# A change to a kernel

A Trainium2 kernel in raw Bass. Each change is traced through the code before it is run; then its result is given, and at the end why.

## The inputs

From the reference program:

~~~python
D_MODEL = 1024
BATCH = 1
SEQ = 512
DEPTH = 1
D_FF = 2816
A_WIDTH = 512
A_GROUPS = 8
A_GROUP_DIM = A_WIDTH // A_GROUPS
CHUNK = 128
B_HEADS = 8
B_QK_DIM = 64
B_V_DIM = 2 * B_QK_DIM
B_WIDTH = B_HEADS * B_V_DIM
ROPE_THETA = 500000.0
ROT_DIM = B_QK_DIM // 4
Q_BLOCK = 128
NORM_EPS = 1e-6
LN_EPS = 1e-5
COL_SIZES = (D_MODEL, D_MODEL, 2 * A_WIDTH,
             B_HEADS * 2 * B_QK_DIM, B_HEADS * 2 * B_QK_DIM, B_WIDTH)
IN_COLS = sum(COL_SIZES)
COL_SPLITS = tuple(int(c) for c in np.cumsum(COL_SIZES)[:-1])
_first_inputs = first_inputs
_narrow_inputs = first_inputs
D_SSM = 512
SSM_GROUP = 16
N_SSM_GROUPS = D_SSM // SSM_GROUP
SSM_STATE = 64
D_ATTN = D_MODEL - D_SSM
HEAD_DIM = 64
N_Q_HEADS = D_ATTN // HEAD_DIM
N_KV_HEADS = 2
Q_PER_KV = N_Q_HEADS // N_KV_HEADS
KV_DIM = N_KV_HEADS * HEAD_DIM
D_IN = D_SSM + D_ATTN + 2 * KV_DIM
WINDOW = 128
BLOCK = 128
N_BUCKETS = 32
MAX_DISTANCE = 128
CONV_WIDTH = 3
N_MOD = 6
EPS = 1e-6
NEG_INF = -1e30
def setup_inputs(seed=0):
    out = dict(first_inputs(seed))
    for name, value in second_inputs(seed + 1).items():
        if name != "x":
            out[name + "_2"] = value
    return out
def setup_inputs(seed=0):
    import zlib
    import numpy as np
    out = dict(_drawn_inputs(seed))
    spreads = {}
    factors = {'a_ln_gain': 4.415,
     'a_ln_bias': 4.485,
     'b_lambda_q1': 53.12,
     'norm1_w_2': 4.799,
     'lam_re_2': 64.0,
     'lam_im_2': 38.496,
     'log_dt_2': 45.56,
     'ssm_b_re_2': 48.976,
     'ssm_b_im_2': 52.64,
     'ssm_c_re_2': 53.52,
     'ssm_c_im_2': 51.296,
     'b_glu_2': 8.0,
     'q_norm_w_2': 8.0,
     'k_norm_w_2': 8.0,
     'sinks_2': 189.535,
     'out_norm_ssm_2': 6.604,
     'out_norm_attn_2': 6.439,
     'norm2_w_2': 4.353,
     'conv_b_2': 8.0}
    for name, (base, spread) in spreads.items():
        noise = np.random.default_rng([zlib.crc32(name.encode()), seed]).standard_normal(out[name].shape)
        drawn = base * np.exp(spread * noise) if base else spread * noise
        out[name] = jnp.asarray(drawn.astype(out[name].dtype))
    for name, factor in factors.items():
        out[name] = (out[name] * factor).astype(out[name].dtype)
    return out
~~~

## The kernel

This version passes the check below. Parts that the changes do not touch are left out, as marked.

~~~python
import math
from contextlib import ExitStack
import numpy as np
import concourse.bass as bass
from concourse import mybir
F32 = mybir.dt.float32
F32R = mybir.dt.float32r
I32 = mybir.dt.int32
ALU = mybir.AluOpType
ACT = mybir.ActivationFunctionType
AX = mybir.AxisListType
P = 128
T = 512
TB = T // P
# ... lines 15 to 17 left out
KF = FF // P
A_W = 512
A_G = 8
HEADS = 8
# ... lines 22 to 74 left out
ROW_COUNTS = tuple(max(a + n for t, a, n in ROWS.values() if t == tile) for tile in range(3))
class Steps:
    def __init__(self, engine, semaphore):
        self.engine, self.semaphore, self.n = engine, semaphore, 0
# ... lines 79 to 82 left out
def build(nc, inp, rel_onehot, out, last="ffn3"):
# ... lines 84 to 89 left out
    with ExitStack() as ctx:
# ... lines 91 to 93 left out
        def S(name):
            if name not in sems:
                sems[name] = ctx.enter_context(nc.semaphore(name))
            return sems[name]
        B = [ctx.enter_context(nc.psum_tensor(f"bank{i}", [P, T], F32)) for i in range(8)]
# ... lines 99 to 102 left out
        tmp = sb("tmp", [P, 6, T])
        rstd = sb("rstd", [P, T])
        ident = sb("ident", [P, P])
# ... lines 106 to 109 left out
        stat = sb("stat", [P, 96])
# ... lines 111 to 136 left out
        h_hi, h_lo, o_tok, yb_hi, yb_lo, rot, sc_a, sc_v, sc_p = overlay(
            2 * KD,
            (0, "h_hi", [P, KD, T], F32R), (KD, "h_lo", [P, KD, T], F32R),
            (0, "o_tok", [P, TB, D], F32), (0, "yb_hi", [P, KD, T], F32R), (KD, "yb_lo", [P, KD, T], F32R),
# ... lines 141 to 153 left out
        vg, u_g, ya_hi, ya_lo, qT, kT, vtok, ga, gb, aT, m_hi, m_lo, ln_g, ln_b, wsT, ws_in, bs, qk_raw0, qk_raw1 = overlay(
# ... lines 155 to 157 left out
            (12, "qT", [P, HEADS, T], F32), (20, "kT", [P, HEADS, T], F32), (28, "vtok", [P, TB, D], F32),
            (36, "ga", [P, KD, T], F32),
            (0, "gb", [P, KD, T], F32), (8, "aT", [P, 2, T], F32),
# ... lines 161 to 166 left out
        (u2, q2T, k2T, v2, bbT, cT, yat, b_in, bb, c_in, bd, bias, hank, k2_dup, q_sq, k_sq, pT, prob,
         z, z_hi, z_lo) = overlay(
# ... lines 169 to 173 left out
            (36, "bd", [P, NS, P], F32), (40, "bias", [P, NQ, 2 * P], F32), (28, "hank", [P, NQ, 2 * P], F32),
# ... lines 175 to 185 left out
        def sw_cols(first, u):
            return stat[:, first + 4 * (u % 2):first + 4 * (u % 2) + 4]
# ... lines 188 to 214 left out
        UNITS = [(h, i) for h in range(HEADS) for i in range(TB)]
# ... lines 216 to 296 left out
        def _(pool):
            done = Steps(pool, S("pool_done"))
            done(pool.memset(ones[:], 1.0))
            done(pool.memset(ident[:], 0.0))
            done(pool.memset(causal[:], 0.0))
            done(pool.affine_select(out=ident[:], in_=ident[:], compare_op=ALU.not_equal, fill=1.0, base=0,
# ... lines 303 to 347 left out
        def _(act):
            done = Steps(act, S("act_done"))
            def split(n, i=None):
# ... lines 351 to 360 left out
                act.copy(w_hi[i % 2][:], w_raw[i % 2][:]).then_inc(S("w_hi_done"), 1)
            def norm(name, tiles, ready, count, shift=None, hi=None, width=D):
# ... lines 363 to 370 left out
                act.activation(rstd[:], B[7][:], ACT.Sqrt, scale=1.0 / width, bias=eps_col).then_inc(S("norm_root"), 1)
                for k in range(count):
                    act.wait_ge(S("norm_h"), at + k + 1)
                    source = tmp[:, 2 + k % 4, :]
                    if shift is None:
                        act.copy(hi[:, k, :], source).then_inc(S("norm_hi"), 1)
                    else:
                        act.activation(hi[:, k, :], source, ACT.Identity, bias=shift(k)).then_inc(S("norm_hi"), 1)
            def rotations(st):
# ... lines 380 to 384 left out
                act.activation(rot_cs[:, 0, :], rot_abs[:], ACT.Sin, scale=-TWO_PI, bias=half_pi_col).then_inc(S("rot_made"), 1)
                act.wait_ge(S("rot_made"), st * 2 + 2)
                act.dma_start(rot_dram[:, bass.ds(st, 1)].rearrange("w s p t -> p (w s) t"), rot_cs[:]).then_inc(S("rot_stored"), 16)
            def swiglu(name):
                base = BASE[name]
                for start, stop, _, rots in PHASES[name]:
                    if not rots:
                        act.wait_ge(S("rot_stored"), 16 * (BESIDE_AT[name] + BESIDE_STEPS + 1))
                    with act.Fori(start, stop) as i:
# ... lines 394 to 401 left out
                        for t in range(2):
                            act.wait_ge(S("hid"), i * 2 + (HID[name] + t + 3))
                            act.copy(hid_hi[:, bass.ds(i * 2 + t, 1), :], tmp[:, 2 + t:3 + t, :]).then_inc(S("hid_hi"), 1)
# ... lines 405 to 446 left out
            for half in range(2):
                own = slice(64 * half, 64 * half + 64)
                act.activation(s5[own, 2, :], log_dt[own, half::2], ACT.Exp).then_inc(S("prep_a"), 1)
            act.wait_ge(S("prep_v"), 1)
            act.activation(small[:, 10:12], small[:, 8:10], ACT.Exp).then_inc(S("prep_a"), 1)
            act.wait_ge(S("prep_v"), 2)
            act.activation(s5[:, 3, :], s5[:, 15, :], ACT.Exp).then_inc(S("prep_a"), 1)
            act.wait_ge(S("prep_v"), 3)
            for angle, sine, cosine in ((s5[:, 4, :], s5[:, 6, :], s5[:, 7, :]), (ang[:, 0], sin_t[:], cos_t[:])):
                act.activation(sine, angle, ACT.Sin).then_inc(S("prep_a"), 1)
                done(act.activation(cosine, angle, ACT.Abs))
                act.activation(cosine, cosine, ACT.Sin, scale=-1.0, bias=half_pi_col).then_inc(S("prep_a"), 1)
# ... lines 459 to 461 left out
            if "mixer" in stages:
# ... lines 463 to 469 left out
                norm("nm", x, lambda eng, k: wait_x(eng, "ffn1", k), KD)
                def tokens(name, evacuate):
                    n = PART[name][0]
                    split(n + 2)
                    for b in range(TB):
                        if b == TB - 1:
                            split(n + 3)
                        act.wait_ge(S("pe_done"), used(n + 1, b + 1))
                        evacuate(b)
                def features(name, evacuate):
                    n, panels, _ = PART[name]
                    for i in range(panels):
                        for t in range(2):
                            if t == 1:
                                split(n + i + 2)
                            act.wait_ge(S("pe_done"), used(n + i, 2 * t + 2))
                            evacuate(2 * i + t)
                tokens("v_gm", lambda b: act.activation(vg[:, b, :], B[b][:], ACT.Gelu).then_inc(S("v_gm_out"), 1))
                features("u_gm", lambda t: act.activation(u_g[:, t, :], bank_of(t)[:], ACT.Gelu).then_inc(S("u_gm_out"), 1))
                act.wait_ge(S("ln_var"), 1)
                act.activation(stat[:, 40:44], stat[:, 36:40], ACT.Sqrt, bias=ln_eps_col).then_inc(S("ln_root"), 1)
                def turned(j):
                    dst = (qT, kT)[j // 2]
                    for f in range(4):
                        act.wait_ge(S("qk_t"), 4 * j + f + 1)
                        act.copy(dst[:, 4 * (j % 2) + f, :], B[4 + f % 2][:]).then_inc(S("qk_t_out"), 1)
                for j in range(4):
                    raw = qk_raw[j % 2]
                    if j >= 2:
                        act.wait_ge(S("qk_t"), 4 * (j - 1))
                    tokens(f"qk{j}", lambda b: act.copy(raw[:, b, :], B[b][:]).then_inc(S(f"qk{j}_out"), 1))
                    act.wait_ge(S(f"qk{j}_out"), TB)
                    if j:
                        act.wait_ge(S("qk_done"), j)
                    act.activation(tmp[:, 0:4, :], raw[:], ACT.Square).then_inc(S("qk_sq"), 1)
                    act.wait_ge(S("qk_ssq"), j + 1)
                    act.activation(stat[:, 0:32], stat[:, 0:32], ACT.Sqrt, scale=1.0 / QK, bias=eps_col).then_inc(S("qk_root"), 1)
                    if j == 1:
                        for f in range(2):
                            act.wait_ge(S("ws_t"), f + 1)
                            act.copy(wsT[:, 4 * f:4 * f + 4, :], B[6 + f][:].rearrange("p (g t) -> p g t", g=4)).then_inc(S("ws_t_out"), 1)
                        for f in range(4):
                            act.wait_ge(S("ya_h"), 2 * f + 2)
                            act.copy(ya_hi[:, f, :], tmp[:, 4 + f % 2, :]).then_inc(S("ya_hi_out"), 1)
                    if j:
                        turned(j - 1)
                for g in range(2):
                    if g == 0:
                        act.wait_ge(S("ya_h"), 8)
                    tokens(f"v{g}", lambda b: act.copy(vtok[:, b, g * T:(g + 1) * T], B[b][:]).then_inc(S(f"v{g}_out"), 1))
                    if g == 0:
                        turned(3)
                features("g_a", lambda t: act.activation(ga[:, t, :], bank_of(t)[:], ACT.Sigmoid).then_inc(S("g_a_out"), 1))
                for i in range(2):
                    split(PART["a_proj"][0] + i + 2)
                features("g_b", lambda t: act.activation(gb[:, t, :], bank_of(t)[:], ACT.Sigmoid).then_inc(S("g_b_out"), 1))
                def soft(u):
                    h, i = UNITS[u]
# ... lines 528 to 557 stand in the diff
                    act.wait_ge(S("yb_h"), h + 1)
                    act.copy(yb_hi[:, h, :], tmp[:, h % 4, :]).then_inc(S("yb_hi_out"), 1)
                def parts(name, evacuate=None):
                    n, panels, outs = PART[name]
                    for i in range(panels):
                        split(n + i + 2)
                        if evacuate:
                            for t in range(outs // panels):
                                evacuate(i * outs // panels + t)
                def m_hi_out(t):
                    act.wait_ge(S("m_h"), t + 1)
                    act.copy(m_hi[:, t, :], tmp[:, t % 4, :]).then_inc(S("m_hi_out"), 1)
                parts("b_proj", m_hi_out)
                parts("w_out")
            if "ffn2" in stages:
                norm("n2", x, lambda eng, k: wait_x(eng, "mixer", k), KD)
                swiglu("ffn2")
                down("ffn2")
            if "mix2" in stages:
                s5_b = [inp[f"ssm_b_{part}_2"].rearrange("o (s two) n h -> (two n) (o s) h", two=2) for part in ("re", "im")]
                wait_x(act, "ffn2", KD - 1)
                for i in range(2):
                    act.dma_start(b_in[:, i], s5_b[i]).then_inc(S("s5_landed"), 16)
                    c_v = inp[f"ssm_c_{('re', 'im')[i]}_2"].rearrange("o (c g) h n -> (g h) (o c) n", c=4)
                    for twice in range(2):
                        act.dma_start(c_in[:, i, :, twice, :], c_v).then_inc(S("s5_landed"), 16)
                act.wait_ge(S("band_stored"), 16)
                act.dma_start(hank[:], bass.AP(band_dram, 0, [[1, P], [BAND, NQ], [1, 2 * P]])).then_inc(S("hank_landed"), 16)
                act.wait_ge(S("mod_made"), 2)
                norm("p1", x, lambda eng, k: wait_x(eng, "ffn2", k), KD, shift=lambda k: mod[:, k:k + 1])
                n = PART["u2"][0]
                for i in range(2):
                    for t in range(2):
                        if t == 1:
                            split(n + i + 2)
                        act.wait_ge(S("pe_done"), used(n + i, 2 * t + 2))
                        act.copy(u2[:, 2 * i + t, :], bank_of(2 * i + t)[:]).then_inc(S("u2_out"), 1)
                for g in range(4):
                    act.wait_ge(S("bias_flipped"), g + 1)
                    act.copy(bias[:, 2 * g:2 * g + 2, :], B[4 + g][:].rearrange("p (h k) -> p h k", h=2)).then_inc(S("bias_out"), 1)
                for g in range(8):
                    act.wait_ge(S("bb_t"), g + 1)
                    act.copy(bbT[:, g // 4, 4 * (g % 4):4 * (g % 4) + 4, :],
                             B[4 + g % 2][:].rearrange("p (s c) -> p s c", s=4)).then_inc(S("bb_t_out"), 1)
                n = PART["q2"][0]
                split(n + 2)
                for b in range(TB):
                    if b == TB - 1:
                        split(n + 3)
                    act.wait_ge(S("pe_done"), used(n + 1, b + 1))
                    act.copy(q2_raw[:, b, :], B[b][:]).then_inc(S("q2_out"), 1)
                act.wait_ge(S("q2_out"), TB)
                act.activation(q_sq[:], q2_raw[:], ACT.Square).then_inc(S("qk2_sq"), 1)
                n = PART["kv2"][0]
                for b in range(TB):
                    act.wait_ge(S("pe_done"), used(n, b + 1))
                    act.copy(k2_raw[:, b, :], B[b][:, 0:NKV * QK]).then_inc(S("k2_out"), 1)
                    for twice in range(2):
                        act.copy(v2[:, b, :, twice, :], B[b][:, NKV * QK:2 * NKV * QK].rearrange("p (n d) -> p n d", n=NKV)).then_inc(S("v2_out"), 1)
# ... lines 617 to 620 left out
                act.activation(stat[:, 0:40], stat[:, 0:40], ACT.Sqrt, scale=1.0 / QK, bias=eps_col).then_inc(S("qk2_root"), 1)
                for f in range(6):
                    act.wait_ge(S("qk2_t"), f + 1)
                    dst = q2T[:, f, :] if f < 4 else k2T[:, f - 4, :]
                    act.copy(dst, B[4 + f % 2][:]).then_inc(S("qk2_t_out"), 1)
                def sw_exp(u):
# ... lines 627 to 629 left out
                    for h in range(4):
                        p = prob[:, u % 2, h, lo:]
                        act.activation(p, p, ACT.Exp, bias=sw_cols(48, u)[:, h:h + 1], accum_out=sw_cols(56, u)[:, h:h + 1]).then_inc(S("sw_exp"), 1)
                    act.activation(sw_cols(64, u), sw_cols(64, u), ACT.Exp).then_inc(S("sw_exp"), 1)
                def sw_turned(u):
                    if u >= 2:
                        act.wait_ge(S("sw_pv"), u - 1)
                    for i, kb in enumerate(SW_BLOCKS[u]):
                        act.wait_ge(S("sw_t"), SW_BEFORE[u] + i + 1)
                        act.copy(pT[:, u % 2, kb, :], B[5 + kb][:]).then_inc(S("sw_t_out"), 1)
                def sw_out(u):
# ... lines 641 to 643 left out
                    for half in range(2):
                        rows_of = slice(64 * half, 64 * half + 64)
                        act.copy(yat[rows_of, 2 * n:2 * n + 2, b * P:(b + 1) * P], o[rows_of, :, half, :]).then_inc(S("sw_out"), 1)
# ... lines 647 to 655 left out
                for t in range(4):
                    act.wait_ge(S("z_out"), t + 1)
                    act.copy(z_hi[:, t, :], z[:, t, :]).then_inc(S("z_hi_out"), 1)
                n = PART["glu"][0]
                split(n + 2)
                for t in range(4):
                    act.wait_ge(S("pe_done"), used(n, t + 1))
                    act.activation(tmp[:, 4 + t % 2, :] if t < 2 else tmp[:, t, :], bank_of(t)[:], ACT.Sigmoid, bias=col("b_glu_2", t)).then_inc(S("glu_gate"), 1)
# ... lines 664 to 667 left out
            if "ffn3" in stages:
                norm("p2", x, lambda eng, k: wait_x(eng, "mix2", k), KD, shift=lambda k: mod[:, 24 + k:25 + k])
                base = BASE["ffn3"]
                with act.Fori(0, GU_STEPS) as i:
                    for half in range(2):
                        split(i * 2 + (base + 2 + half), base + half)
                        for t in range(2):
                            act.wait_ge(S("pe_done"), i * 8 + (4 * base + 4 * half + 2 * t + 2))
                            act.wait_ge(S("hid"), i * 2 + (HID["ffn3"] + t + 1))
                            act.activation(tmp[:, 2 * half + t, :], B[2 * half + t][:], ACT.Identity,
                                           scale=col_at("conv_w_2:2", i * 2, KF * half + t),
                                           bias=col_at("conv_b_2", i * 2, KF * half + t)).then_inc(S("ffn3_own"), 1)
# ... lines 680 to 682 left out
                    for t in range(2):
                        act.wait_ge(S("hid"), i * 2 + (HID["ffn3"] + t + 3))
                        act.copy(hid_hi[:, bass.ds(i * 2 + t, 1), :], tmp[:, 4 + t:5 + t, :]).then_inc(S("hid_hi"), 1)
                down("ffn3")
            for b in range(TB):
                act.wait_ge(S("out_t"), 2 * b + 2)
                act.copy(x_in[:, b, T:D], B[4 + (2 * b + 1) % 4][:]).then_inc(S("out_turned1"), 1)
        @block.vector
        def _(dve):
# ... lines 692 to 700 left out
            def norm(name, tiles, count, gain, shift=None, hi=None, lo=None):
# ... lines 702 to 704 left out
                done(dve.reciprocal(rstd[:], rstd[:]))
# ... lines 706 to 813 left out
            for i in range(2):
                done(dve.tensor_tensor(lam_in[:, 2 * i, :], lam_in[:, 2 * i, :], lam_in[:, 2 * i + 1, :], ALU.mult))
                ins = dve.tensor_reduce(small[:, 8 + i:9 + i], lam_in[:, 2 * i, :], AX.X, ALU.add)
# ... lines 817 to 841 left out
            posf = stat[:, 0:TB]
# ... lines 843 to 858 left out
            done(dve.reciprocal(tv, tv))
# ... lines 860 to 869 left out
            if "mixer" in stages:
# ... lines 871 to 882 left out
                dve.tensor_copy(stat[:, 36:40], tmp[:, 5, 1:2 * TB:2]).then_inc(S("ln_var"), 1)
                part_splits("u_gm")
                dve.wait_ge(S("ln_root"), 1)
                done(dve.reciprocal(stat[:, 40:44], stat[:, 40:44]))
                dve.wait_ge(S("ln_landed"), 32)
                for b in range(TB):
                    done(dve.tensor_scalar(vg[:, b, :], vg[:, b, :], tmp[:, 5, 2 * b:2 * b + 1], stat[:, 40 + b:41 + b],
                                           ALU.subtract, ALU.mult))
                    done(dve.tensor_tensor(vg[:, b, :], vg[:, b, :], ln_g[:], ALU.mult))
                    dve.tensor_tensor(vg[:, b, :], vg[:, b, :], ln_b[:], ALU.add).then_inc(S("ln_out"), 1)
                def heads(j):
                    raw = qk_raw[j % 2][:].rearrange("p b (h d) -> p (b h) d", d=QK)
                    n = TB * HEADS
                    dve.wait_ge(S("qk_sq"), j + 1)
                    dve.tensor_reduce(stat[:, 0:n], tmp[:, 0:4, :].rearrange("p b (h d) -> p (b h) d", d=QK), AX.X, ALU.add).then_inc(S("qk_ssq"), 1)
                    dve.wait_ge(S("qk_root"), j + 1)
                    done(dve.reciprocal(stat[:, 0:n], stat[:, 0:n]))
                    done(dve.tensor_tensor(raw, raw, spread(stat[:, 0:n], [P, n, QK]), ALU.mult))
                    done(dve.tensor_tensor(raw, raw, gains[:, j // 2:j // 2 + 1, :].to_broadcast([P, n, QK]), ALU.mult))
                    raw4 = qk_raw[j % 2][:].rearrange("p b (h d) -> p b h d", d=QK)
                    r1, r2 = raw4[:, :, :, 0:ROT], raw4[:, :, :, ROT:2 * ROT]
                    shape = [P, TB, HEADS, ROT]
                    cos_b, sin_b = (a[:].unsqueeze(2).to_broadcast(shape) for a in (cos_t, sin_t))
                    t = [tmp[:, 0, 256 * (i % 2):256 * (i % 2) + 256] if i < 2 else tmp[:, 1, 256 * (i % 2):256 * (i % 2) + 256] for i in range(4)]
                    t = [a.rearrange("p (b h d) -> p b h d", b=TB, h=HEADS) for a in t]
                    dve.wait_ge(S("qk_ssq"), j + 1)
                    done(dve.tensor_tensor(t[0], r1, cos_b, ALU.mult))
                    done(dve.tensor_tensor(t[1], r2, sin_b, ALU.mult))
                    done(dve.tensor_tensor(t[2], r2, cos_b, ALU.mult))
                    done(dve.tensor_tensor(t[3], r1, sin_b, ALU.mult))
                    done(dve.tensor_tensor(r1, t[0], t[1], ALU.subtract))
                    dve.tensor_tensor(r2, t[2], t[3], ALU.add).then_inc(S("qk_done"), 1)
                def gmlp():
                    dve.wait_ge(S("bs_landed"), 32)
                    dve.wait_ge(S("u_gm_out"), 4)
                    for f in range(4):
                        y = tmp[:, 4 + f % 2, :]
                        dve.wait_ge(S("f_done"), f + 1)
                        dve.tensor_tensor(y.rearrange("p (c t) -> p c t", c=TB), B[6 + f % 2][:].rearrange("p (c t) -> p c t", c=TB),
                                          bs[:, f:f + 1, :].to_broadcast([P, TB, P]), ALU.add).then_inc(S("ya_h"), 1)
                        dve.wait_ge(S("ya_h"), 2 * f + 1)
                        dve.tensor_tensor(y, y, u_g[:, f, :], ALU.mult).then_inc(S("ya_h"), 1)
                        dve.wait_ge(S("ya_hi_out"), f + 1)
                        dve.tensor_tensor(ya_lo[:, f, :], y, ya_hi[:, f, :].bitcast(F32), ALU.subtract).then_inc(S("ya_split"), 1)
                for j in range(4):
                    part_splits(f"qk{j}")
                    heads(j)
                    if j == 1:
                        gmlp()
                part_splits("v0")
                part_splits("v1")
                part_splits("g_a")
                n = PART["a_proj"][0]
                for i in range(2):
                    for t in range(4):
                        dve.wait_ge(S("pe_done"), used(n + i, t + 1))
                        g = ga[:, 4 * i + t, :]
                        dve.wait_ge(S("g_a_out"), 4 * i + t + 1)
                        dve.tensor_tensor(g, g, bank_of(t)[:], ALU.mult).then_inc(S("a_proj_out"), 1)
                    split(n + i + 2)
# ... lines 943 to 959 stand in the diff
                    a = tmp[:, 4 + s, :keys]
                    dve.tensor_scalar(a, tmp[:, 2 * s, :keys], r[:, 0:1], None, ALU.mult).then_inc(S("at_a"), 1)
# ... lines 962 to 971 stand in the diff
                    o = o_tok[:, i, :].rearrange("p (h d) -> p h d", h=HEADS)
                    dve.tensor_tensor(o, o, spread(stat[:, 16 + i * HEADS:16 + (i + 1) * HEADS], [P, HEADS, P]), ALU.mult).then_inc(S("o_scaled"), 1)
                dve.wait_ge(S("yb_t"), HEADS)
                for h in range(HEADS + 1):
                    if h < HEADS:
                        if h >= 4:
                            dve.wait_ge(S("yb_split"), h - 3)
                        dve.tensor_scalar(tmp[:, h % 4, :], B[h][:], col("b_subln", 0), 1.0 - LAM_INIT, ALU.mult, ALU.mult).then_inc(S("yb_h"), 1)
                    if h:
                        dve.wait_ge(S("yb_hi_out"), h)
                        dve.tensor_tensor(yb_lo[:, h - 1, :], tmp[:, (h - 1) % 4, :], yb_hi[:, h - 1, :].bitcast(F32), ALU.subtract).then_inc(S("yb_split"), 1)
                n, panels, _ = PART["b_proj"]
                for i in range(panels):
                    for t in range(2 * i, 2 * i + 2):
                        y = tmp[:, t % 4, :]
                        dve.wait_ge(S("pe_done"), used(n + i, 2 * (t % 2) + 2))
                        if t >= 4:
                            dve.wait_ge(S("m_split"), t - 3)
                        dve.tensor_tensor(y, gb[:, t, :], bank_of(t)[:], ALU.mult).then_inc(S("b_proj_out"), 1)
                        dve.wait_ge(S("b_proj_out"), t + 1)
                        dve.tensor_tensor(y, y, ga[:, t, :], ALU.add).then_inc(S("m_h"), 1)
                    split(n + i + 2)
                    for t in range(2 * i, 2 * i + 2):
                        dve.wait_ge(S("m_hi_out"), t + 1)
                        dve.tensor_tensor(m_lo[:, t, :], tmp[:, t % 4, :], m_hi[:, t, :].bitcast(F32), ALU.subtract).then_inc(S("m_split"), 1)
                n, panels, _ = PART["w_out"]
                for i in range(panels):
                    for t in range(2 * i, 2 * i + 2):
                        dve.wait_ge(S("pe_done"), used(n + i, 2 * (t % 2) + 2))
                        dve.tensor_tensor(x[:, t, :], x[:, t, :], bank_of(t)[:], ALU.add).then_inc(S("mixer_x"), 1)
                    split(n + i + 2)
            if "ffn2" in stages:
                norm("n2", x, KD, lambda k: col("ffn2_norm", k))
                swiglu("ffn2")
                down("ffn2", lambda j, t: 0.5)
            if "mix2" in stages:
                dve.wait_ge(S("mod_made"), 2)
                for i, name in enumerate(("norm1_w_2", "norm2_w_2")):
                    at = 8 + 24 * i
                    done(dve.scalar_tensor_tensor(gain2[:, i, :], mod[:, at:at + 8], 1.0, cols(name), ALU.add, ALU.mult))
                norm("p1", x, KD, lambda k: gain2[:, 0, k:k + 1], lambda k: mod[:, k:k + 1])
                n, panels, _ = PART["u2"]
                for i in range(panels):
                    split(n + i + 2)
                dve.wait_ge(S("s5_landed"), 96)
                shape = [P, NS, SG]
                f_re_b, f_im_b = (s5[:, row, :].unsqueeze(2).to_broadcast(shape) for row in (11, 12))
                t = [tmp[:, 4, 256 * i:256 * i + 256].rearrange("p (s h) -> p s h", s=NS) for i in range(2)]
                for part, (first, second, op) in enumerate(((0, 1, ALU.subtract), (1, 0, ALU.add))):
                    done(dve.tensor_tensor(t[0], b_in[:, first], f_re_b, ALU.mult))
                    done(dve.tensor_tensor(t[1], b_in[:, second], f_im_b, ALU.mult))
                    done(dve.tensor_tensor(bb[:, part], t[0], t[1], op))
                for part in range(2):
                    if part:
                        dve.wait_ge(S("bb_t"), 4)
                    done(dve.memset(bd[:], 0.0))
                    for s4 in range(4):
# ... lines 1029 to 1045 left out
                dve.tensor_reduce(stat[:, 0:32], q_sq[:].rearrange("p b (h d) -> p (b h) d", d=QK), AX.X, ALU.add).then_inc(S("qk2_ssq"), 1)
                dve.wait_ge(S("qk2_sq"), 2)
                dve.tensor_reduce(stat[:, 32:40], k_sq[:].rearrange("p b (h d) -> p (b h) d", d=QK), AX.X, ALU.add).then_inc(S("qk2_ssq"), 1)
                split(PART["kv2"][0] + 2)
                dve.wait_ge(S("qk2_root"), 1)
                done(dve.reciprocal(stat[:, 0:40], stat[:, 0:40]))
                q_v = q2_raw[:].rearrange("p b (h d) -> p (b h) d", d=QK)
                k_v = k2_raw[:].rearrange("p b (h d) -> p (b h) d", d=QK)
                done(dve.tensor_tensor(q_v, q_v, spread(stat[:, 0:32], [P, 32, QK]), ALU.mult))
                dve.tensor_tensor(q_v, q_v, gains[:, 2:3, :].to_broadcast([P, 32, QK]), ALU.mult).then_inc(S("qk2_made"), 1)
                done(dve.tensor_tensor(k_v, k_v, spread(stat[:, 32:40], [P, 8, QK]), ALU.mult))
# ... lines 1057 to 1059 left out
                def sw_max(u):
# ... lines 1061 to 1067 left out
                    for odd in range(2):
                        first = 4 * n + odd
                        dve.wait_ge(S("sw_s"), 2 * u + odd + 1)
                        dve.tensor_tensor(p[:, odd:odd + 3:2, lo:], B[5 + odd][:].rearrange("p (h k) -> p h k", h=2)[:, :, lo:],
                                          bias[:, first:first + 3:2, lo:], ALU.add).then_inc(S("sw_read"), 1)
                    sinks = sink[:, 4 * n:4 * n + 4]
                    dve.wait_ge(S("sw_read"), 2 * u + 2)
                    done(dve.tensor_reduce(sw_cols(72, u), p[:, :, lo:], AX.X, ALU.max))
# ... lines 1076 to 1078 left out
                def sw_scale(u):
# ... lines 1080 to 1083 left out
                    done(dve.reciprocal(sw_cols(80, u), sw_cols(80, u)))
# ... lines 1085 to 1167 left out
        def _(pe):
            def products(out_ap, terms, first=True, last=True):
                for i, (stationary, moving) in enumerate(terms):
                    mm = pe.matmul(out_ap, stationary, moving, start=first and i == 0, stop=last and i == len(terms) - 1)
                return mm
# ... lines 1173 to 1189 left out
            def stream(out_ap, terms, total, first=True, last=True):
                for i, (stationary, moving) in enumerate(terms):
                    mm = pe.matmul(out_ap, stationary, moving, start=first and i == 0, stop=last and i == total - 1)
                return mm
# ... lines 1194 to 1199 left out
            def gate_up(name, h_name, free):
                base = BASE[name]
                for start, stop, mods, _ in PHASES.get(name, ((0, GU_STEPS, False, False),)):
                    with pe.Fori(start, stop) as i:
# ... lines 1204 to 1209 left out
                        if mods:
                            pe.wait_ge(S("mod_step"), i * KD + (KD * (BESIDE_AT[name] + 1) + MOD_SLOTS))
                            for s4 in range(4):
                                mm = pe.matmul(B[6][:, bass.ds(i * 4 + s4, 1)], mod_acc[:, s4 * P:(s4 + 1) * P], ones[:, 0:1], start=True, stop=True)
                            mm.then_inc(S("mod_acc_free"), 1)
            def down(name):
# ... lines 1216 to 1220 left out
                with pe.Fori(0, 2) as j:
                    for c in range(8):
# ... lines 1223 to 1227 left out
                        for t in range(2):
                            terms = feature_terms(base + c, kn, PC, t * P, hid_hi, hid_lo, None, k0)
                            mm = stream(B[c // 4 * 2 + t][:], terms, 3 * kn, c % 4 == 0, c % 4 == 3)
                            if c % 4 == 3:
                                mm.then_inc(S("pe_done"), 2)
                        if c % 4 < 3:
                            mm.then_inc(S("pe_done"), 4)
            pe.sem_inc(S("mod_acc_free"), 1)
            pe.wait_ge(S("pool_done"), 5)
            for k in range(KD):
# ... lines 1238 to 1240 left out
                for b in range(TB):
                    mm = pe.transpose(B[4 + k % 4][:, b * P:(b + 1) * P], x_in[:, b, k * P:(k + 1) * P], ident[:])
                mm.then_inc(S("x_t"), 1)
                if k == 3:
                    pe.wait_ge(S("rows_landed"), 16 * len(ROWS))
                    for tile in range(3):
                        n = ROW_COUNTS[tile]
                        pe.transpose(B[0][:, tile * P:tile * P + n], rows[0:n, tile, :], ident[0:n, 0:n]).then_inc(S("rows_t"), 1)
# ... lines 1249 to 1262 left out
            if "mixer" in stages:
# ... lines 1264 to 1270 left out
                def tokens(name, before, first=False):
                    n = PART[name][0]
                    for half in range(2):
                        pe.wait_ge(S("w_split"), n + half + 1)
                        for b in range(TB):
                            if half == 0 and before:
                                pe.wait_ge(S(before[0]), before[1] - 3 + b)
                            mm = stream(B[b][:], token_terms(n + half, 4, T, b, h_hi, h_lo,
                                                             (lambda i: pe.wait_ge(S("norm_split"), NORM["nm"] + 4 * half + i + 1)) if first and b == 0 else None, 4 * half),
                                        12, half == 0, half == 1)
                            if half:
                                mm.then_inc(S("pe_done"), 1)
                        if half == 0:
                            mm.then_inc(S("pe_done"), 4)
                def features(name, evac, before, hi, lo, wait=None):
                    n, panels, outs = PART[name]
                    for t in range(outs):
                        i, per = divmod(t, outs // panels)
                        if per == 0:
                            pe.wait_ge(S("w_split"), n + i + 1)
                        if t >= 4:
                            pe.wait_ge(S(evac), t - 3)
                        elif before:
                            pe.wait_ge(S(before[0]), before[1] - 3 + t)
                        k, c = (4, T) if outs // panels == 4 else (KD, PC)
                        stream(bank_of(t)[:], feature_terms(n + i, k, c, per * P, hi, lo, wait if t == 0 else None), 3 * k)\
                            .then_inc(S("pe_done"), 4 // (outs // panels))
                def turn(j):
                    pe.wait_ge(S("qk_done"), j + 1)
                    for f in range(4):
                        if 4 * j + f >= 2:
                            pe.wait_ge(S("qk_t_out"), 4 * j + f - 1)
                        for b in range(TB):
                            mm = pe.transpose(B[4 + f % 2][:, b * P:(b + 1) * P], qk_raw[j % 2][:, b, f * P:(f + 1) * P], ident[:])
                        mm.then_inc(S("qk_t"), 1)
                tokens("v_gm", None, True)
                features("u_gm", "u_gm_out", ("v_gm_out", 4), h_hi, h_lo)
                tokens("qk0", ("u_gm_out", 4))
                tokens("qk1", ("qk0_out", 4))
                pe.wait_ge(S("mod_made"), 1)
                pe.wait_ge(S("ws_masked"), 1)
                for f in range(2):
                    for g in range(4):
                        mm = pe.transpose(B[6 + f][:, g * P:(g + 1) * P], ws_in[:, 4 * f + g, :], ident[:])
                    mm.then_inc(S("ws_t"), 1)
                pe.wait_ge(S("ws_t_out"), 2)
                pe.wait_ge(S("ln_out"), TB)
                for f in range(4):
                    if f >= 2:
                        pe.wait_ge(S("ya_h"), 2 * (f - 1))
                    for half in range(2):
                        g = 2 * f + half
                        for c in range(TB):
                            mm = pe.matmul(B[6 + f % 2][64 * half:64 * half + 64, c * P:(c + 1) * P],
                                           vg[:, c, g * 64:(g + 1) * 64], wsT[:, g, :], start=True, stop=True)
                    mm.then_inc(S("f_done"), 1)
                turn(0)
                tokens("qk2", ("qk1_out", 4))
                turn(1)
                tokens("qk3", ("qk2_out", 4))
                turn(2)
                tokens("v0", ("qk3_out", 4))
                turn(3)
                tokens("v1", ("v0_out", 4))
                features("g_a", "g_a_out", ("v1_out", 4), h_hi, h_lo)
                features("a_proj", "a_proj_out", ("g_a_out", 8), ya_hi, ya_lo, lambda k: pe.wait_ge(S("ya_split"), k + 1))
# ... lines 1337 to 1362 stand in the diff
                    s = u % 2
# ... lines 1364 to 1377 stand in the diff
                    for b in range(TB):
                        mm = pe.transpose(B[h][:, b * P:(b + 1) * P], o_tok[:, b, h * P:(h + 1) * P], ident[:])
                    mm.then_inc(S("yb_t"), 1)
                pe.wait_ge(S("yb_h"), HEADS)
                features("b_proj", "b_proj_out", None, yb_hi, yb_lo, lambda k: pe.wait_ge(S("yb_split"), k + 1))
                features("w_out", "mixer_x", ("b_proj_out", 8), m_hi, m_lo, lambda k: pe.wait_ge(S("m_split"), k + 1))
            if "ffn2" in stages:
                wait_x(pe, "mixer", KD - 1)
                norm("n2", KD)
                gate_up("ffn2", "n2", silu_free("ffn2"))
                down("ffn2")
            if "mix2" in stages:
                wait_x(pe, "ffn2", KD - 1)
                pe.wait_ge(S("mod_made"), 2)
                norm("p1", KD)
                features("u2", "u2_out", None, h_hi, h_lo, ready("p1"))
                pe.wait_ge(S("hank_landed"), 16)
                pe.wait_ge(S("flip_made"), 1)
                for g in range(4):
                    pe.matmul(B[4 + g][:], causal[:], hank[:, 2 * g:2 * g + 2, :], start=True, stop=True).then_inc(S("bias_flipped"), 1)
                pe.wait_ge(S("bias_out"), 4)
                pe.wait_ge(S("s5_landed"), 96)
                for part in range(2):
                    for c in range(4):
                        mm = pe.transpose(B[6 + part][:, c * P:(c + 1) * P], c_in[:, part, c].rearrange("p w n -> p (w n)"), ident[:])
                    mm.then_inc(S("c_t"), 1)
                for g in range(8):
                    if g % 4 == 0:
                        pe.wait_ge(S("bd_made"), 8 * (g // 4 + 1))
                    if g >= 2:
                        pe.wait_ge(S("bb_t_out"), g - 1)
                    for i in range(4):
                        mm = pe.transpose(B[4 + g % 2][:, i * P:(i + 1) * P], bd[:, 4 * (g % 4) + i, :], ident[:])
                    mm.then_inc(S("bb_t"), 1)
                tokens("q2", ("u2_out", 4))
                n = PART["kv2"][0]
                pe.wait_ge(S("w_split"), n + 1)
                for b in range(TB):
                    pe.wait_ge(S("q2_out"), b + 1)
                    stream(B[b][:, 0:PC], token_terms(n, KD, PC, b, h_hi, h_lo), 3 * KD).then_inc(S("pe_done"), 1)
                for f in range(6):
                    if f == 0:
                        pe.wait_ge(S("qk2_made"), 1)
                        pe.wait_ge(S("bb_t_out"), 8)
                    if f == 4:
                        pe.wait_ge(S("qk2_made"), 3)
                    if f >= 2:
                        pe.wait_ge(S("qk2_t_out"), f - 1)
                    for b in range(TB):
                        source = q2_raw[:, b, f * P:(f + 1) * P] if f < 4 else k2_dup[:, b, f - 4].rearrange("p w d -> p (w d)")
                        mm = pe.transpose(B[4 + f % 2][:, b * P:(b + 1) * P], source, ident[:])
                    mm.then_inc(S("qk2_t"), 1)
                pe.wait_ge(S("v2_out"), 8)
                pe.wait_ge(S("k2_out"), TB)
                pe.wait_ge(S("c_out"), 16)
                pe.wait_ge(S("qk2_t_out"), 6)
                def sw_scores(u):
                    b, n = SW_UNITS[u]
# ... lines 1436 to 1438 left out
                    for slot in range(2):
                        for odd in range(2):
                            half = slice(64 * odd, 64 * odd + 64)
                            mm = pe.matmul(B[5 + odd][:, slot * 2 * P + lo:(slot + 1) * 2 * P], q2T[half, 2 * n + slot, b * P:(b + 1) * P],
                                           k2T[half, n, (b - 1) * P + lo:(b + 1) * P], start=True, stop=True)
                            if slot:
                                mm.then_inc(S("sw_s"), 1)
                def sw_turn(u):
                    pe.wait_ge(S("sw_p"), u + 1)
                    for kb in SW_BLOCKS[u]:
                        for h in range(4):
                            mm = pe.transpose(B[5 + kb][:, h * P:(h + 1) * P], prob[:, u % 2, h, kb * P:(kb + 1) * P], ident[:])
                        mm.then_inc(S("sw_t"), 1)
                def sw_values(u):
# ... lines 1453 to 1456 left out
                    products(B[7][:], [(v2[:, b - 1 + kb, n].rearrange("p w d -> p (w d)"), pT[:, u % 2, kb, :]) for kb in SW_BLOCKS[u]])\
# ... lines 1458 to 1464 left out
                def outputs(st):
# ... lines 1466 to 1469 left out
                    products(B[4][:], [(cT[:, i % 2, st, :], scan_product(st, i)) for i in SCAN_TERMS],
# ... lines 1471 to 1495 left out
            for b in range(TB):
                for half in range(2):
# ... lines 1498 to 1500 left out
                    for k in range(4):
                        mm = pe.transpose(B[4 + (2 * b + half) % 4][:, k * P:(k + 1) * P], x[:, 4 * half + k, b * P:(b + 1) * P], ident[:])
                    mm.then_inc(S("out_t"), 1)
# ... lines 1504 to 1537 left out
~~~

## The check

Each version is built for the chip and then run in the instruction-level simulator with its race detector on. The run must end, and the outputs must be finite and agree with the reference within bounds. A version can fail by a data race, a semaphore race, a deadlock, NaN or inf, wrong values, a read of memory that it has not written, or a refusal by the build. The simulator fills memory that was never written with NaN and refuses most reads of bytes that still belong to an earlier tile.

## Change 1, to the kernel above

~~~diff
--- before.py
+++ after.py
@@ -528,30 +528,32 @@
                     keys = (i + 1) * P
                     s = u % 2
                     for m in range(2):
+                        bank = 2 * (u % 3) + m
                         act.wait_ge(S("at_max"), 2 * u + m + 1)
                         if u >= 2:
                             act.wait_ge(S("at_a"), 2 * (u - 1))
-                        act.activation(tmp[:, 2 * s + m, :keys], B[2 * s + m][:, :keys], ACT.Exp,
-                                       bias=stat[:, 2 * s + m:2 * s + m + 1],
-                                       accum_out=stat[:, 4 + 2 * s + m:5 + 2 * s + m]).then_inc(S("at_exp"), 1)
+                        act.activation(tmp[:, 2 * s + m, :keys], B[bank][:, :keys], ACT.Exp, bias=stat[:, bank:bank + 1],
+                                       accum_out=stat[:, 6 + 2 * s + m:7 + 2 * s + m]).then_inc(S("at_exp"), 1)
                 def a_turned(u):
                     keys = (UNITS[u][1] + 1) * P
                     act.wait_ge(S("at_t"), u + 1)
                     if u >= 2:
                         act.wait_ge(S("at_pv"), u - 1)
-                    act.copy(aT[:, u % 2, :keys], B[4 + u % 2][:, :keys]).then_inc(S("at_t_out"), 1)
+                    act.copy(aT[:, u % 2, :keys], B[6][:, :keys]).then_inc(S("at_t_out"), 1)
                 def o_out(u):
                     h, i = UNITS[u]
                     act.wait_ge(S("at_pv"), u + 1)
-                    done(act.copy(o_tok[:, i, h * P:(h + 1) * P], B[6 + u % 2][:, 0:P]))
+                    done(act.copy(o_tok[:, i, h * P:(h + 1) * P], B[7][:, u % 2 * P:(u % 2 + 1) * P]))
                     act.activation(rstd[:, 0:P], o_tok[:, i, h * P:(h + 1) * P], ACT.Square,
                                    accum_out=stat[:, 16 + i * HEADS + h:17 + i * HEADS + h]).then_inc(S("at_o"), 1)
-                for u in range(len(UNITS) + 1):
-                    if u < len(UNITS):
-                        soft(u)
-                    if u >= 1:
-                        a_turned(u - 1)
+                soft(0)
+                for u in range(len(UNITS)):
+                    if u + 1 < len(UNITS):
+                        soft(u + 1)
+                    a_turned(u)
+                    if u:
                         o_out(u - 1)
+                o_out(len(UNITS) - 1)
                 act.wait_ge(S("at_o"), len(UNITS))
                 act.activation(stat[:, 16:48], stat[:, 16:48], ACT.Sqrt, scale=1.0 / P, bias=eps_col).then_inc(S("at_root"), 1)
                 for h in range(HEADS):
@@ -943,17 +945,17 @@
                 part_splits("g_b")
                 def row_max(u):
                     keys = (UNITS[u][1] + 1) * P
-                    s = u % 2
                     for m in range(2):
+                        bank = 2 * (u % 3) + m
                         dve.wait_ge(S("at_s"), 2 * u + m + 1)
-                        dve.tensor_reduce(stat[:, 2 * s + m:2 * s + m + 1], B[2 * s + m][:, :keys], AX.X, ALU.max,
+                        dve.tensor_reduce(stat[:, bank:bank + 1], B[bank][:, :keys], AX.X, ALU.max,
                                           negate=True).then_inc(S("at_max"), 1)
                 def differ(u):
                     keys = (UNITS[u][1] + 1) * P
                     s = u % 2
-                    r = stat[:, 8 + 2 * s:10 + 2 * s]
+                    r = stat[:, 10 + 2 * s:12 + 2 * s]
                     dve.wait_ge(S("at_exp"), 2 * u + 2)
-                    done(dve.reciprocal(r, stat[:, 4 + 2 * s:6 + 2 * s]))
+                    done(dve.reciprocal(r, stat[:, 6 + 2 * s:8 + 2 * s]))
                     done(dve.tensor_tensor(r[:, 1:2], r[:, 1:2], neg_lam, ALU.mult))
                     if u >= 2:
                         dve.wait_ge(S("at_t"), u - 1)
@@ -962,10 +964,11 @@
                     dve.wait_ge(S("at_a"), 2 * u + 1)
                     dve.scalar_tensor_tensor(a, tmp[:, 2 * s + 1, :keys], r[:, 1:2], a, ALU.mult, ALU.add).then_inc(S("at_a"), 1)
                 row_max(0)
+                row_max(1)
                 for u in range(len(UNITS)):
-                    if u + 1 < len(UNITS):
-                        row_max(u + 1)
                     differ(u)
+                    if u + 2 < len(UNITS):
+                        row_max(u + 2)
                 dve.wait_ge(S("at_root"), 1)
                 done(dve.reciprocal(stat[:, 16:48], stat[:, 16:48]))
                 for i in range(TB):
@@ -1337,26 +1340,25 @@
                 features("g_b", "g_b_out", ("a_proj_out", 8), h_hi, h_lo)
                 def scores(u):
                     h, i = UNITS[u]
-                    s = u % 2
                     keys = (i + 1) * P
                     if u == 0:
                         pe.wait_ge(S("g_b_out"), 8)
                         pe.wait_ge(S("qk_t_out"), 16)
-                    if u >= 2:
-                        pe.wait_ge(S("at_exp"), 2 * (u - 1))
+                    if u >= 3:
+                        pe.wait_ge(S("at_exp"), 2 * (u - 2))
                     for m in range(2):
                         half = slice(64 * m, 64 * m + 64)
-                        bank = B[2 * s + m]
+                        bank = B[2 * (u % 3) + m]
                         pe.matmul(bank[:, :keys], qT[half, h, i * P:(i + 1) * P], kT[half, h, :keys], start=True, stop=False)
                         pe.matmul(bank[:, i * P:keys], ident[:], causal[:], start=False, stop=True).then_inc(S("at_s"), 1)
                 def weigh(u):
                     h, i = UNITS[u]
                     s = u % 2
                     pe.wait_ge(S("at_a"), 2 * u + 2)
-                    if u >= 2:
-                        pe.wait_ge(S("at_t_out"), u - 1)
+                    if u:
+                        pe.wait_ge(S("at_t_out"), u)
                     for j in range(i + 1):
-                        mm = pe.transpose(B[4 + s][:, j * P:(j + 1) * P], tmp[:, 4 + s, j * P:(j + 1) * P], ident[:])
+                        mm = pe.transpose(B[6][:, j * P:(j + 1) * P], tmp[:, 4 + s, j * P:(j + 1) * P], ident[:])
                     mm.then_inc(S("at_t"), 1)
                 def values(u):
                     h, i = UNITS[u]
@@ -1364,14 +1366,17 @@
                     pe.wait_ge(S("at_t_out"), u + 1)
                     if u >= 2:
                         pe.wait_ge(S("at_o"), u - 1)
-                    products(B[6 + s][:, 0:P], [(aT[:, s, j * P:(j + 1) * P], vtok[:, j, h * P:(h + 1) * P])
+                    products(B[7][:, s * P:(s + 1) * P], [(aT[:, s, j * P:(j + 1) * P], vtok[:, j, h * P:(h + 1) * P])
                                                 for j in range(i + 1)]).then_inc(S("at_pv"), 1)
                 scores(0)
+                scores(1)
                 for u in range(len(UNITS)):
-                    if u + 1 < len(UNITS):
-                        scores(u + 1)
+                    if u + 2 < len(UNITS):
+                        scores(u + 2)
                     weigh(u)
-                    values(u)
+                    if u:
+                        values(u - 1)
+                values(len(UNITS) - 1)
                 pe.wait_ge(S("at_o"), len(UNITS))
                 pe.wait_ge(S("o_scaled"), TB)
                 for h in range(HEADS):
~~~

### Trace

1. Hunks in order.
   - ACT `soft`: score banks become `2 * (u % 3) + m` (banks 0 to 5), the bias is `stat` column `bank`, and sums go to columns 6 to 9.
   - ACT `a_turned` reads `B[6]`, and `o_out` reads `B[7]` at column block `u % 2`.
   - ACT loop: `soft(0)`; then `soft(u+1)`, `a_turned(u)`, `o_out(u-1)`; then a final `o_out(31)`.
   - DVE `row_max` uses the three-way banks and columns 0 to 5. `differ` reads sums 6 to 9 and keeps `r` in 10 to 13. The loop leads by two units.
   - PE `scores` uses three-way banks and waits `at_exp` 2(u-2) from u=3. `weigh` uses `B[6]` and waits `at_t_out` u. `values` writes `B[7][:, s*P:(s+1)*P]`. The loop is `scores(u+2)`, `weigh(u)`, `values(u-1)`, and ends with `values(31)`.

2. Do the new `stat` columns overlap? Maxima take 0..5, sums 6..9, `r` 10..13, and the squares start at 16. The ranges are disjoint. Where `neg_lam` lives is in lines left out. Column `bank` is rewritten by `row_max(u+3)`, which waits `at_s` 2u+7. That comes from `scores(u+3)`, which waits `at_exp` 2(u+1), so both exponentials of `soft(u)` have completed. Three slots with a lag of three are consistent.

3. Sums and `tmp[:, 2s+m]` are still two-way. `soft(u+2)` waits `at_a` >= 2(u+1), the second increment of `differ(u)`, which follows its reads of the sums, of `r` and of both tiles. `differ(u+2)` rewrites `r` only after `at_exp` 2u+6, which lies behind that wait. The rewrite is ordered.

4. Can the score banks be overwritten early? Take u=3: banks 0 and 1, wait `at_exp` >= 2, so `soft(0)` is complete, and it had waited `at_max` 1 and 2. Both readers of unit 0 are finished. For u=31: banks 2 and 3, wait 58, which covers unit 28, also 28 % 3 = 1. At first use, banks 4 and 5 enter with `scores(2)`, after the waits `g_b_out` 8 and `qk_t_out` 16 of `scores(0)`. The mapping of `bank_of` is left out, but those waits cover all `g_b` evacuations and the turned q/k. The `g_b` call started behind `a_proj_out` 8.

5. `B[6]`: `weigh(u)` waits `at_t_out` >= u, so the copy of unit u-1 has finished before any transpose writes. ACT's `a_turned(u)` waits `at_t` u+1. One bank, strictly alternating. `tmp[:, 4+s]` is rewritten by `differ(u)` after `at_t` >= u-1, meaning `weigh(u-2)` is complete. `aT[:, u%2]` is rewritten after `at_pv` >= u-1, so `values(u-2)` is complete.

6. Does the reordered pipeline hang?
   - u=0: PE issues scores 0, 1, 2 and `weigh(0)` needs `at_a` 2. DVE runs `row_max(0)`, `row_max(1)`, then `differ(0)`, which needs `at_exp` 2 from `soft(0)`. ACT goes on to `soft(1)` with `at_max` 4 and then `a_turned(0)`.
   - u=1: `scores(3)` needs `at_exp` 2. `weigh(1)` needs `at_a` 4 and `at_t_out` 1, and `differ(1)` needs `at_exp` 4, already issued. `values(0)` needs `at_t_out` 1. ACT `soft(2)` needs `at_max` 6, given by DVE after `differ(0)`, and `at_a` 2. Then `a_turned(1)` needs `at_t` 2 and `o_out(0)` needs `at_pv` 1.
   - u=15: `values(14)` needs `at_t_out` 15 and `at_o` 13, and `o_out(12)` sits in ACT's trip 13. ACT's `a_turned(15)` needs `at_pv` 14, from `values(13)` in PE trip 14.
   - End: `values(31)` needs `at_t_out` 32 and `at_o` 30; `o_out(30)` and `o_out(31)` follow with `at_pv` 31 and 32. No cycle appears.

7. `B[7]` now holds two units side by side. Is the reader of one half ordered with the writer of the other? The writer `values(u)` waits:
   `pe.wait_ge(S("at_t_out"), u + 1)` and `pe.wait_ge(S("at_o"), u - 1)`.
   The reader is `act.copy(o_tok[...], B[7][:, u % 2 * P:(u % 2 + 1) * P])`.
   Take u=1. PE starts `values(1)` into columns 128..255 once `at_t_out` is 2, with no `at_o` wait since u<2. The increment to 2 comes from `a_turned(1)`, and the next thing ACT issues is `o_out(0)`, whose wait `at_pv` >= 1 is met by `values(0)`. It reads columns 0..127. Both belong to `B[7]`, on all 128 partitions.

8. Does another wait in front of `values(1)` imply `at_o` 1? PE trip 2 starts with `scores(4)`, waiting `at_exp` 4 (`soft(1)`), then `weigh(2)`, waiting `at_a` 6 and `at_t_out` 2. `at_a` 6 needs `differ(2)`, which needs `at_exp` 6 from `soft(2)` and `at_t` 1. `soft(2)` precedes `a_turned(1)` and `o_out(0)` on ACT. So nothing reaches `o_out(0)`. In the other direction, `o_out(0)` waits only for `at_pv` 1, not 2.

9. A middle unit, u=15: `values(15)` waits `at_t_out` 16 and `at_o` 14, so `o_out(13)` is done. `o_out(14)` follows `a_turned(15)` and reads columns 0..127 while PE may write 128..255. At the end, `values(31)` waits `at_o` 30, leaving `o_out(30)` free. The same gap recurs for every unit from 1 on. By bytes the halves are disjoint and the same half is protected by `at_o` u-1. By bank they are not: the PSUM page of the Trainium skill states that a TensorE write and a ScalarE read of one bank and quadrant collide even at disjoint columns, without arbitration, so guarding must be by bank. The old code put the two units in `B[6]` and `B[7]`.

10. Would accumulation in `B[7]` also break? `values(u-1)` is finished in PE order before the first `start=True` of `values(u)`, so no open group loses its bits; the older half keeps its data. The numbers would be right apart from the collision. Operand shapes are legal: 128 fp32 columns within a 2 KiB bank. After the loop, `at_o` 32 guards the reuse of all banks by the `yb_t` transposes.

11. Weighing: slots, columns, banks 0 to 6 and progress hold. The fault is the unordered pair on `B[7]`: PE `values(u)` against ACT's copy in `o_out(u-1)`, both released by `a_turned(u)`. `weigh(u+1)` can delay PE, so the actual overlap depends on timing, but no semaphore orders the pair, and the race detector should report a PSUM bank conflict. The remaining doubt is whether it compares banks or only bytes. Forecast: data race.

Verdict before the run: it fails with a data race (chance of passing: 17 in 100).

### Result

The version failed with a data race.

~~~text
PsumBankConflict: PSUM bank conflict (core 0): PE WRITE(bank7) and the earlier Activation READ(bank7) both use PSUM bank 7, partitions 0-31, and nothing orders them: the earlier instruction is Activation instruction #311 and engine PE is only synchronized with Activation instructions through #310.
Prior Instruction I-1476 : ACT TensorCopy wait:S[at_pv]>=1 out=[dt.float32@o_tok_set:[[4096, 128], [1, 128]]] in=[dt.float32@bank7_set:[[512, 128], [1, 128]]]  update:S[act_done]++1
Current Instruction I-7595 :  PE Matmult wait:S[at_t_out]>=2 out=[dt.float32@bank7_set+128:[[512, 128], [1, 128]]] in=[dt.float32@vtok_set:[[4096, 128], [1, 128]], dt.float32@aT_set+512:[[1024, 128], [1, 128]]] start_tensor_calc=True stop_tensor_calc=False tile_size=(128, 128) tile_position=(0, 0) 
~~~

## Trying a fix

Steps 7 and 11 found it: the Activation read of bank7 with at_pv>=1 is `o_out(0)`, and the PE matmul at bank7_set+128 with at_t_out>=2 is `values(1)`. The `at_o` wait still admits one outstanding copy; a shared bank requires `at_o` >= u from u=1.

~~~diff
--- before.py
+++ after.py
@@ -1365,6 +1365,6 @@
                     s = u % 2
                     pe.wait_ge(S("at_t_out"), u + 1)
-                    if u >= 2:
-                        pe.wait_ge(S("at_o"), u - 1)
+                    if u:
+                        pe.wait_ge(S("at_o"), u)
                     products(B[7][:, s * P:(s + 1) * P], [(aT[:, s, j * P:(j + 1) * P], vtok[:, j, h * P:(h + 1) * P])
                                                 for j in range(i + 1)]).then_inc(S("at_pv"), 1)
~~~

With `at_o` >= u, `o_out(u-1)` has completed before `values(u)` touches `B[7]`, in either half. The new risk is a deadlock, but `o_out(u-1)` needs only `at_pv` u from `values(u-1)` and an ACT trip whose inputs precede `values(u)` on PE; at the end, `values(31)` needs `o_out(30)`. The waits on banks 0 to 6 look complete. What remains is a second fault hidden by the first, perhaps through left-out lines. Chance of passing: 91 in 100.

The patched version passed the check.

The pass confirms that the message's pair is ordered and that the stricter wait blocks nothing; the patched version was not run on a chip. The patch cures the fault. It gives up the overlap of `values(u)` with the copy and square of `o_out(u-1)`, so the second column block no longer lets `values(u)` start before unit u-1 has been copied out of `B[7]`. The square does not read `B[7]`; it is waited for because `at_o` is raised by it, as in the kernel before the change. Banks 0 to 5, `B[6]` and the reordered loops stay. No other printed place needs the same mend.

## Why change 1 failed

The deciding rule is in the Trainium skill's PSUM page: accesses by two engines are kept apart by bank and 32-partition quadrant, so disjoint columns do not help. In the kernel before the change, `B[6 + u % 2]` and `B[6 + s]` gave neighbouring units different banks, and `at_o` >= u-1 guarded the reuse of the same one.

On a chip, not run, an overlap of the two accesses would raise `PSUM_COLLISION`, and the reader could get wrong data, by that page. Whether they overlap depends on timing.

The trace in hindsight. Step 7 decided it by naming the pair that the message reports; step 8 showed that no earlier PE wait implies `at_o` 1, and step 9 that the gap recurs at later units. All three hold. Step 11's doubt, whether the detector "compares banks or only bytes", is settled: it reports bank 7 although the write starts at +128. The patched version supports steps 2 to 6, since it keeps their banks, columns and waits, except that the `at_o` waits of `values` in step 6 are one stricter, and it still ends. Step 2 left `neg_lam` open and step 4 relied on the `g_b` and `qk_t` waits because `bank_of` is left out; the run named no fault at either. Step 4's last sentence is false as written: by the wait `before[1] - 3 + t` in `features`, the first `g_b` output waits for `a_proj_out` 5, and only the fourth waits for 8. The forecast does not rest on it, since `scores(0)` waits for `g_b_out` 8.

To carry over. When a change packs two double-buffered PSUM outputs from separate banks into column blocks of one bank, check that each TensorE write is ordered, in one direction or the other, with the other block's reader wherever the two share a 32-partition quadrant, not only with the reader of its own block.
